# A change to a kernel

A Trainium2 kernel in raw Bass. Each change is traced through the code before it is run; then its result is given, and at the end why.

## The inputs

From the reference program:

~~~python
D_MODEL = 1024
BATCH = 1
SEQ = 512
DEPTH = 2
EPS = 1e-6
HEAD_DIM = 64
Q_BLOCK = 128
LRU_WIDTH = 512
LRU_BLOCKS = 8
LRU_BLOCK = LRU_WIDTH // LRU_BLOCKS
CONV_WIDTH = 4
LRU_C = 8.0
NSA_HEADS = 8
NSA_KV_GROUPS = 2
NSA_HPG = NSA_HEADS // NSA_KV_GROUPS
CMP_LEN = 32
CMP_STRIDE = 16
CMP_HIDDEN = 128
SLC_LEN = 64
SLC_TOPN = 8
WIN = 512
FORCE_SCORE = 1e4
DSA_HEADS = 16
DSA_KV_HEADS = 2
DSA_HPG = DSA_HEADS // DSA_KV_HEADS
IDX_HEADS = 8
IDX_DIM = 64
IDX_TOPK_MAX = 256
D_FF = -(-8 * D_MODEL // (3 * 256)) * 256
NSA_Q = NSA_HEADS * HEAD_DIM
NSA_KV = NSA_KV_GROUPS * HEAD_DIM
IN0_SIZES = (LRU_WIDTH, LRU_WIDTH, NSA_Q, NSA_KV, NSA_KV, NSA_KV, NSA_KV, NSA_KV, NSA_KV, NSA_HEADS * 3)
IN0 = sum(IN0_SIZES)
MIX0 = LRU_WIDTH + NSA_Q
IN1_SIZES = (DSA_HEADS * HEAD_DIM, DSA_KV_HEADS * HEAD_DIM, DSA_KV_HEADS * HEAD_DIM, IDX_HEADS * IDX_DIM, IDX_DIM, IDX_HEADS)
IN1 = sum(IN1_SIZES)
MIX1 = DSA_HEADS * HEAD_DIM
A_WIDTH = D_MODEL // 2
CHUNK = 128
BLOCK = 128
def setup_inputs(seed=0):
    out = dict(first_inputs(seed))
    for name, value in second_inputs(seed + 1).items():
        if name != "x":
            out[name + "_2"] = value
    return out
def setup_inputs(seed=0):
    import zlib
    import numpy as np
    out = dict(_drawn_inputs(seed))
    spreads = {}
    factors = {'l0_norm_mix': 3.32,
     'l0_norm_ffn': 2.95,
     'l0_mod_b': 2.993,
     'l0_conv_b': 4.936,
     'l0_lru_ba': 8.0,
     'l0_lru_bx': 8.0,
     'l0_cmp_pe_k': 7.447,
     'l0_cmp_w1_k': 2.783,
     'l0_cmp_w2_k': 2.684,
     'l1_norm_mix': 3.877,
     'l1_norm_ffn': 2.92,
     'l1_mod_b': 4.042,
     'even_norm_g_2': 3.423,
     'even_b_in_2': 3.221,
     'even_v_ln_g_2': 8.0,
     'even_v_ln_b_2': 8.0,
     'even_b_s_2': 6.364,
     'even_conv_b_2': 3.26,
     'even_conv_ln_g_2': 16.002,
     'even_conv_ln_b_2': 16.433,
     'odd_norm_g_2': 8.0,
     'ffn_norm_g_2': 3.054,
     'ffn_conv_b_2': 3.133,
     'final_norm_g_2': 8.092}
    for name, (base, spread) in spreads.items():
        noise = np.random.default_rng([zlib.crc32(name.encode()), seed]).standard_normal(out[name].shape)
        drawn = base * np.exp(spread * noise) if base else spread * noise
        out[name] = jnp.asarray(drawn.astype(out[name].dtype))
    for name, factor in factors.items():
        out[name] = (out[name] * factor).astype(out[name].dtype)
    return out
~~~

## The kernel

This version passes the check below. Parts that the changes do not touch are left out, as marked.

~~~python
from contextlib import ExitStack
import numpy as np
import concourse.bass as bass
from concourse import mybir
F32 = mybir.dt.float32
F32R = mybir.dt.float32r
ALU = mybir.AluOpType
ACT = mybir.ActivationFunctionType
AX_X = mybir.AxisListType.X
P = 128
D = 1024
T = 512
KB = D // P
QB = T // P
HD = 64
SCALE = HD ** -0.5
EPS = 1e-6
# ... lines 18 to 100 left out
def build(nc, A):
    with ExitStack() as ctx:
        base = (nc.sbuf_base + 63) // 64 * 64
        place = [base]
        def sb(name, shape, dt=F32, at=None):
            size = int(np.prod(shape[1:])) * 4
            where = place[0] if at is None else at
            if at is None:
                place[0] += (size + 63) // 64 * 64
            return nc.alloc_sbuf_tensor_at(name, list(shape), dt, offset=where)
        def sem(name):
            return ctx.enter_context(nc.semaphore(name))
        bank = [ctx.enter_context(nc.psum_tensor(f"bank{n}", [P, 512], F32)) for n in range(8)]
# ... lines 114 to 116 left out
        x = sb("x", [P, KB, T])
        hx = place[0]
        h_hi = sb("h_hi", [P, KB, T], F32R)
        h_lo = sb("h_lo", [P, KB, T], F32R)
        raw = sb("raw", [P, RING, KB * P])
        mx = place[0] + 2 * RING * KB * P * 4
        w_hi = sb("w_hi", [P, RING, KB * P], F32R)
        w_lo = sb("w_lo", [P, RING, KB * P], F32R)
        assert place[0] == mx
        modraw = sb("modraw", [P, 2, KB * P])
        modsum = sb("modsum", [P, SUMS, P])
        cols = sb("cols", [P, N_COLS])
        ident = sb("ident", [P, P])
        ones = sb("ones", [P, P])
# ... lines 131 to 136 stand in the diff
        mask_at = place[0]
        mask = sb("mask", [P, QB, T])
        blocks = sb("blocks", [P, 2, CMP_STRIDE, 64], at=mask_at)
        cmask = sb("cmask", [P, QB, 32])
        stat = sb("stat", [P, 3, 64])
        w_small = sb("w_small", [P, KB, 24])
        wg_hi = sb("wg_hi", [P, KB, 24], F32R)
        wg_lo = sb("wg_lo", [P, KB, 24], F32R)
        gT = sb("gT", [P, T])
        cst = sb("cst", [P, 4, QB, 8])
        vdiag = sb("vdiag", [P, 4, HD])
        small = sb("small", [P, QB, 24])
        gx = place[0]
        g_hi = sb("g_hi", [P, KB, T], F32R)
        g_lo = sb("g_lo", [P, KB, T], F32R)
# ... lines 152 to 156 left out
        def g(name, shape, kib, dt=F32):
            return sb(name, shape, dt, at=gx + int(kib * 1024))
        def v(name, shape, kib):
            return sb(name, shape, at=vx + int(kib * 1024))
        def s(name, shape, kib):
            return sb(name, shape, at=sx + int(kib * 1024))
        first_mods = [sb(f"first_mods{n}", [P, 4, KB * P], at=at)
                      for n, at in enumerate((hx + 16 * 1024, gx, gx + 16 * 1024, vx))]
        sq0 = s("sq0", [P, KB, T], 0)
        sq = s("sq", [P, 2, T], 0)
        acc = s("acc", [P, T], 4)
        acc2 = s("acc2", [P, T], 6)
        rb = s("rb", [P, T], 8)
# ... lines 170 to 174 left out
        yout = g("yout", [P, KB, T], 0)
# ... lines 176 to 194 left out
        sp = sb("sp", [P, 6, LC])
# ... lines 196 to 200 left out
        k1 = sb("k1", [P, T], at=mx)
# ... lines 202 to 214 left out
        diag16 = sb("diag16", [P, 16, P], at=mask_at)
# ... lines 216 to 220 left out
        q3 = sb("q3", [P, KB, T], at=hx)
        k3 = sb("k3", [P, KB, T], at=hx + 16 * 1024)
# ... lines 223 to 242 left out
        lo_ready = sem("lo_ready")
        panel_done = sem("panel_done")
        bank_free = sem("bank_free")
        mod_summed = sem("mod_summed")
        mod_used = sem("mod_used")
        csil_ready = sem("csil_ready")
        squares_ready = sem("squares_ready")
        squares_added = sem("squares_added")
        acc_ready = sem("acc_ready")
        two_added = sem("two_added")
        sums_ready = sem("sums_ready")
# ... lines 254 to 261 stand in the diff
        h_lo_ready = sem("h_lo_ready")
        yout_ready = sem("yout_ready")
        yout_stored = sem("yout_stored")
        silu_ready = sem("silu_ready")
        cgate_ready = sem("cgate_ready")
        prod_ready = sem("prod_ready")
        f_hi_ready = sem("f_hi_ready")
        f_lo_ready = sem("f_lo_ready")
        score_ready = sem("score_ready")
        masked_ready = sem("masked_ready")
        exp_ready = sem("exp_ready")
        pt_done = sem("pt_done")
# ... lines 274 to 351 left out
        one, zero = plain[:, 0:1], plain[:, 1:2]
        H_OF = {0: 0, 1: 1, 2: 2, 3: 3, 5: 4, 7: 5, 8: 6, 9: 7}
        SQ_AT = [KB * (r - (r > 6)) for r in range(12)]
        LAST_BY_PE = (1, 2, 3, 10)
        ADD_AT = [SQ_AT[r] - KB * (r > 0) - sum(q < r for q in LAST_BY_PE) for r in range(12)]
# ... lines 357 to 362 left out
        def gain(r, k):
            if r < 4:
                return gains[:, r * KB + k:r * KB + k + 1]
            if r == 5:
                return gain45[:, k:k + 1]
            return col({4: "final1", 7: "ffn2", 8: "odd", 9: "ffn3", 10: "final2"}[r], k)
        def shift(r, k):
# ... lines 370 to 372 left out
            return zero
# ... lines 374 to 392 left out
                return (ksT, kwT)[br - 1][rows_of(b), 0:n]
            return k1[rows_of(b), 0:n] if run == 1 else k3[rows_of(b), c, 0:n]
        def place_of(pair, b):
            c = pair[1]
            return 2 * c + b
        def v_of(run, pair, b, j):
            _, c, br = pair
            if run == 0:
                return vtok0[:, j, P * (br - 1) + HD * b:P * (br - 1) + HD * b + HD]
            if run == 1:
                return v1t[:, j, HD * b:HD * b + HD]
# ... lines 404 to 409 stand in the diff
        GROUPS = [N_PAIR // size for size in GROUP]
        OT_AT = [sum(GROUPS[:run]) for run in range(3)]
        FIRST_OUT = (4, 0, 0)
        def group_of(run, n):
            return n // GROUP[run]
        def group_ended(run, n):
            return n >= 0 and n % GROUP[run] == GROUP[run] - 1
        def blocks_of(run, n, of):
            i = PAIRS1[n][0]
            both = sorted(TURNS[0] if i in TURNS[0] else TURNS[1])
            assert both[0] == min(PAIRS0[n][0], PAIRS0[n ^ 1][0])
            return of[:, both[0]:both[1] + 1:both[1] - both[0], :]
# ... lines 422 to 428 left out
        def out_block(run, n, of):
            k = FIRST_OUT[run] + (PAIRS0, PAIRS1, PAIRS1)[run][n][1]
            return blocks_of(run, n, of[:, k, :].rearrange("p (i t) -> p i t", i=QB))
# ... lines 432 to 441 left out
        def _(sp_):
            def load_raw(p, slot=None, after=None):
                if after is not None:
                    sp_.wait_ge(lo_ready, after)
                sp_.dma_start(raw[:, p % RING if slot is None else slot, :], A["panels"][p])\
                    .then_inc(raw_landed[p % RING if slot is None else slot], 16)
            def load_pair(m, after):
                sp_.wait_ge(mod_summed, after)
                sp_.dma_start(modraw[:, :, :], A["pairs"][m]).then_inc(mod_landed, 16)
            def load_first(n):
                sp_.dma_start(first_mods[n][:, :, :], A["first"][n]).then_inc(first_landed[n], 16)
            sp_.dma_start(cols[:, :], A["cols"]).then_inc(consts_landed, 16)
            sp_.dma_start(x[:, :, :], A["x"]).then_inc(x_landed, 16)
# ... lines 455 to 460 left out
            sp_.dma_start(modraw[:, :, :], A["pairs"][0]).then_inc(mod_landed, 16)
            for p in range(P_FFN0):
                load_raw(p + RING, after=p + 1)
                if PAIR_AT.get(p, 0) > 0:
                    load_pair(PAIR_AT[p], summed(PAIR_AT[p] - 1))
            with sp_.Fori(0, (MOD_UNTIL - P_FFN0) // 4) as it:
                for j in range(4):
                    p = P_FFN0 + j
                    load_raw(it * 4 + (p + RING), (p + RING) % RING, it * 4 + (p + 1))
                    if p in PAIR_AT:
                        load_pair(it * 2 + PAIR_AT[p], it * 2 + summed(PAIR_AT[p] - 1))
            p_first = MOD_UNTIL + RING
            n = (N_PANELS - p_first) // 4
# ... lines 474 to 479 stand in the diff
        def _(pool):
            def split_lo(p, slot):
                pool.wait_ge(hi_ready, p + 1)
                pool.tensor_tensor(w_lo[:, slot, :], raw[:, slot, :], w_hi[:, slot, :].bitcast(F32), ALU.subtract)\
                    .then_inc(lo_ready, 1)
            def split_from(p0, n):
                if n >= RING:
                    with pool.Fori(0, n // RING) as it:
                        for j in range(RING):
                            split_lo(it * RING + (p0 + j), (p0 + j) % RING)
                for p in range(p0 + n // RING * RING, p0 + n):
                    split_lo(p, p % RING)
            def weights(run, n):
# ... lines 493 to 496 left out
                pool.tensor_tensor(both, both, stat[:, 2, u:u + 2].rearrange("p (b o) -> p b o", o=1)
                                   .broadcast_to((P, 2, w)), ALU.mult).then_inc(weights_ready, 1)
# ... lines 499 to 503 left out
            def recurrence_low(c):
                pool.wait_ge(y_hi, c + 1)
                of = (2, 3, 0, 1)[c]
                pool.tensor_tensor(h_lo[:, of, :], ya[:, of, :], h_hi[:, of, :].bitcast(F32), ALU.subtract).then_inc(y_lo, 1)
# ... lines 508 to 528 left out
            pool.affine_select(out=wsT[:, :, :], in_=wsT[:, :, :], compare_op=ALU.is_ge, fill=0.0, base=0,
                               pattern=[[0, 8], [1, P]], channel_multiplier=-1).then_inc(ws_masked, 1)
            split_from(P_AG, P_TAP + RING - P_AG)
            for p in range(P_TAP + RING, P_OUT2 + RING):
                split_lo(p, p % RING)
                for k in taps_beside(p - RING):
                    pool.wait_ge(tap_made, k)
                    pool.tensor_tensor(cout[:, 1, :], cout[:, 1, :], tapped[:, k % 2, :], ALU.add).then_inc(tap_added, 1)
                    pool.drain()
            split_from(P_OUT2 + RING, P_OUT3 + 2 - P_OUT2 - RING)
            weights(2, 0)
# ... lines 540 to 545 stand in the diff
                pe.matmul(out, w_h, m_h, start=start, stop=False)
                pe.matmul(out, w_h, m_l, start=False, stop=False)
                return pe.matmul(out, w_l, m_h, start=False, stop=stop)
            def first_batch(n):
                pe.wait_ge(first_landed[n], 16)
                if n == 3:
                    pe.wait_ge(first_added, 1)
                for k in range(KB):
                    pe.matmul(FIRST_BANK[n][:, 0:1], first_mods[n][:, 0, P * k:P * k + P], csil[:, k:k + 1],
                              start=(k == 0), stop=(k == KB - 1))
                pe.wait_ge(mod_summed, n + 1)
                for w in range(1, 4):
                    m = pe.matmul(FIRST_BANK[n][:, w:w + 1], modsum[:, w, :], ones[:, 0:1], start=True, stop=True)
                m.then_inc(mod_used, 1)
            def mod_pair(m, summed_value, column, slot):
                pe.wait_ge(mod_summed, summed_value)
                for w in range(2):
                    last = pe.matmul(column(w), modsum[:, slot + w, :], ones[:, 0:1], start=True, stop=True)
                last.then_inc(mod_used, 1)
# ... lines 565 to 619 left out
                            pe.wait_ge(bank_free, q - RING + 1)
                        for k in ks:
                            pe.wait_ge(f_lo_ready, f + k + 1)
                            m = three(bank[at][:, :], w_hi[:, at, P * k:P * k + P], w_lo[:, at, P * k:P * k + P],
                                      m_hi[:, k, :], m_lo[:, k, :], k == 0, k == size - 1)
                        if ks[0]:
                            m.then_inc(panel_done, 1)
                if p < MOD_UNTIL:
                    with_mods(p + 1)
            def with_mods(p):
                if p in PAIR_AT:
# ... lines 631 to 645 stand in the diff
                for j in range(QB):
                    m = pe.matmul(to[:, P * j:P * j + P], root[:, at + j:at + j + 1].broadcast_to((P, P)), ident[:, :],
                                  start=True, stop=True)
                m.then_inc(rstd_ready, 1)
            def rstd(r):
                column_sums(r)
                spread(r, bank[5], QB)
            def column_sums_twice():
                pe.wait_ge(acc_ready, 5)
                for w, of in enumerate((acc, acc2)):
                    for j in range(QB):
                        m = pe.matmul(bank[4][:, QB * w + j:QB * w + j + 1], of[:, P * j:P * j + P], ones[:, 0:1],
                                      start=True, stop=True)
                m.then_inc(sums_ready, 2)
# ... lines 660 to 754 left out
            for n in range(KB // 2):
                pe.wait_ge(two_added, n + 1)
                for j in range(QB):
                    m = pe.matmul(bank[j][:, 0:1], sq0[:, 2 * n, P * j:P * j + P], ones[:, 0:1],
                                  start=(n == 0), stop=(n == KB // 2 - 1))
            m.then_inc(sums_ready, 1)
# ... lines 761 to 932 left out
            def mean_of(n):
                c = DONE_ORDER[n]
                pe.wait_ge(conv_done, n + 1)
                m = pe.matmul(bank[MEAN_BANK][:, :], ones[:, :], cout[:, c, :], start=(n == 0), stop=(n == 3))
# ... lines 937 to 962 left out
            for c in range(4):
                pe.wait_ge(dev_squares, c + 1)
                for j in range(QB - 1):
                    pe.matmul(bank[DEV_BANK[j]][:, 0:1], sq6[:, c, P * j:P * j + P], ones[:, 0:1], start=(c == 0), stop=(c == 3))
            for c in range(4):
                m = pe.matmul(bank[DEV_BANK[QB - 1]][:, 0:1], sq6[:, c, P * QB - P:P * QB], ones[:, 0:1],
                              start=(c == 0), stop=(c == 3))
            m.then_inc(sums_ready, 1)
# ... lines 971 to 998 left out
        def _(act):
            def split_hi(p, slot=None, landed=None):
                if isinstance(p, int):
                    if p >= N_PANELS:
                        return
                    slot, landed = p % RING, 16 * (p // RING + 1)
                act.wait_ge(raw_landed[slot], landed)
                if not isinstance(p, int) or p >= RING:
                    act.wait_ge(panel_done, p - RING + 1)
                act.activation(w_hi[:, slot, :], raw[:, slot, :], ACT.Copy).then_inc(hi_ready, 1)
            def split_hi_loop(it, p):
                split_hi(it * 4 + p, p % RING, it * 16 + 16 * (p // RING + 1))
            def square(r, n, src, scale=1.0):
                if n >= 2:
# ... lines 1013 to 1025 stand in the diff
                        split_hi(3)
                    act.wait_ge(t_ready, KB * H_OF[r] + k + 1)
                    act.activation(h_hi[:, k, :], tn[:, k % 2, :], ACT.Identity, bias=shift(r, k)).then_inc(h_hi_ready, 1)
            def project(p0, r):
# ... lines 1030 to 1037 stand in the diff
                    act.wait_ge(bank_free, p0 + n + 1)
                    act.activation(FOLD_IN[r][0][:, n, :], x[:, n, :], ACT.Copy, scale=gain(r, n)).then_inc(h_hi_ready, 1)
                    if r == 5:
                        square(4, 2 * n, x[:, n, :])
                        square(4, 2 * n + 1, x[:, n, :], gain(4, n))
                    else:
                        square(r, n, x[:, n, :])
                    split_hi(p0 + n + RING)
            def ffn(layer, p0, r):
                f, p = FC * layer, p0
                for part, size in enumerate(PARTS):
                    with act.Fori(0, size // 2) as it:
                        for a in range(2):
# ... lines 1051 to 1060 left out
                            act.activation(DOWN_FROM[layer][0][:, it * 2 + a, :], prod[:, a, :], ACT.Copy).then_inc(f_hi_ready, 1)
# ... lines 1062 to 1073 left out
            def exponentials(run, n):
                w = P * ((PAIRS0, PAIRS1, PAIRS1)[run][n][0] + 1)
                for b in range(2):
# ... lines 1077 to 1079 left out
                    act.activation(row, row, ACT.Exp, bias=stat[:, 0, u % 64:u % 64 + 1], scale=-1.0,
                                   accum_out=stat[:, 1, u % 64:u % 64 + 1]).then_inc(exp_ready, 1)
            def attention(run):
                pairs_, at = (PAIRS0, PAIRS1, PAIRS1)[run], N_PAIR * run
                def copy_even(n):
# ... lines 1085 to 1088 left out
                    act.activation(probT[:, 2 * (n % 2), 0:w], bank[2][:, 0:w], ACT.Copy).then_inc(pt_even, 1)
                    if odd_by_scalar(run, n):
                        act.wait_ge(pt_done, 2 * (at + n) + 2)
                        act.activation(probT[:, 2 * (n % 2) + 1, 0:w], bank[3][:, 0:w], ACT.Copy).then_inc(pt_odd, 1)
                def recurrence_high(c):
                    act.wait_ge(y_ready, c + 1)
                    of = (2, 3, 0, 1)[c]
                    act.activation(h_hi[:, of, :], ya[:, of, :], ACT.Copy).then_inc(y_hi, 1)
                def out_high(n):
                    act.wait_ge(pv_done, at + n + 1)
                    act.activation(out_block(run, n, OUT_IN[run][0]),
                                   group_bank(run, n)[:, 0:2 * P].rearrange("p (i t) -> p i t", i=2), ACT.Copy)\
# ... lines 1101 to 1115 left out
            act.dma_start(ident[:, :], A["ident"]).then_inc(consts_landed, 16)
# ... lines 1117 to 1119 left out
            act.activation(sp[:, 1, :], sp[:, 0, :], ACT.Exp, scale=-1.0).then_inc(spexp, 1)
# ... lines 1121 to 1125 left out
            act.wait_ge(sums_ready, 1)
            for j in range(QB):
                m = act.activation(root[:, j:j + 1], bank[j][:, 0:1], ACT.Sqrt, bias=EPS, scale=1.0 / D)
            m.then_inc(root_ready, 1)
            act.dma_start(lruw[:, :, :, :], A["lruw"]).then_inc(lru_landed, 16)
            h_high(0)
            act.dma_start(peT[:, :, :], A["pe"]).then_inc(pe_landed, 16)
            act.dma_start(w2[:, :, :], A["w2"]).then_inc(w1_landed, 16)
            act.wait_ge(mod_used, BATCHES)
            act.dma_start(w1[:, :, :, :], A["w1"]).then_inc(w1_landed, 16)
            act.dma_start(w_small[:, :, 0:24], A["w_gates"]).then_inc(small_landed, 16)
            act.dma_start(cmask[:, :, :], A["cmask"]).then_inc(cmask_landed, 16)
            def copy_out(p):
# ... lines 1139 to 1147 left out
                act.activation(out, bank[p % RING][:, :], ACT.Copy).then_inc(bank_free, 1)
# ... lines 1149 to 1152 left out
            def lru_sigmoids(c):
                act.wait_ge(lgate_done, c + 1)
                act.activation(rt[:, c, 0:T], bank[4][:, :], ACT.Sigmoid, bias=col("ba", c)).then_inc(lsig_ready, 1)
                act.activation(inp[:, c, :], bank[5][:, :], ACT.Sigmoid, bias=col("bx", c)).then_inc(lsig_ready, 1)
            def lru_decays(cs):
                for c in cs:
# ... lines 1159 to 1161 left out
                    act.activation(decay[:, c % 2, :], rt[:, c, 0:T], ACT.Exp, scale=sp[:, 2, c:c + 1]).then_inc(ldecay_ready, 1)
                for c in cs:
                    act.wait_ge(ldecay_ready, c + 1)
                    act.activation(rt[:, c, 0:T], rt[:, c, 0:T], ACT.Tanh, scale=sp[:, 5, c:c + 1]).then_inc(ltanh_ready, 1)
                for c in cs:
                    act.wait_ge(ltanh_ready, c + 1)
                    act.activation(rt[:, c, 0:T], rt[:, c, 0:T], ACT.Sqrt).then_inc(lsqrt_ready, 1)
            for p in range(P_OUT0):
                if p == 2:
                    act.wait_ge(small_landed, 16)
                    act.activation(wg_hi[:, :, :], w_small[:, :, :], ACT.Copy).then_inc(gate_split, 1)
# ... lines 1173 to 1179 left out
                elif p == 7:
                    hidden_gelu(1)
                    act.dma_start(mask[:, :, :], A["causal"]).then_inc(masks_landed, 16)
# ... lines 1183 to 1186 left out
                elif p == 12:
                    act.wait_ge(cmax_ready, 1)
                    act.activation(cprob[:, :, :, :], cprob[:, :, :, :], ACT.Exp, scale=SCALE).then_inc(cexp_ready, 1)
# ... lines 1190 to 1192 left out
                elif p == 15:
                    act.wait_ge(cpt_done, 1)
                    for half in range(2):
                        act.activation(cpT[:, half, :, :], bank[4 + half][:, :].rearrange("p (i t) -> p i t", i=QB), ACT.Copy)\
# ... lines 1197 to 1217 left out
            def index_relu(n):
# ... lines 1219 to 1225 left out
                act.activation(row, bank[4 + n % 4][:, 0:P * (i + 1)], ACT.Relu, scale=IDX_SCALE).then_inc(relu_ready, 1)
                if n >= IDX_HEADS:
                    act.drain()
                    act.activation(row, row, ACT.Copy, scale=small[:, i, hh:hh + 1]).then_inc(idx_scaled, 1)
            for n in range(IDX_HEADS):
                index_relu(n)
            for p in range(P_Q1, P_OUT1):
                act.wait_ge(panel_done, p + 1)
                act.activation(q1[:, p - P_Q1, :] if p < P_K1 else k1[:, :], bank[p % RING][:, :], ACT.Copy).then_inc(bank_free, 1)
# ... lines 1235 to 1239 left out
            act.dma_start(wsT[:, :, :], A["wsT"]).then_inc(layer2_landed, 16)
            act.dma_start(rows[:, :, :], A["rows"]).then_inc(layer2_landed, 16)
            act.dma_start(bs[:, :, :], A["bs"]).then_inc(layer2_landed, 16)
# ... lines 1243 to 1248 left out
            act.activation(root[:, 3 * QB:4 * QB], root[:, 2 * QB:3 * QB], ACT.Sqrt, bias=EPS, scale=1.0 / D)\
                .then_inc(root_ready, 1)
            act.wait_ge(rstd_ready, 5)
            act.activation(rb4[:, :], bank[5][:, :], ACT.Copy).then_inc(rb4_ready, 1)
            def make_taps(p):
                for k in taps_beside(p):
# ... lines 1255 to 1258 left out
                    act.activation(tapped[:, k % 2, :], pad[:, 1, k:k + T], ACT.Copy, scale=col("cconv", 4 * k + 1))\
                        .then_inc(tap_made, 1)
            for c in range(4):
# ... lines 1262 to 1268 left out
                act.activation(sg[:, c % 2, :], bank[p % RING][:, :], ACT.Sigmoid, bias=col("bgg", c)).then_inc(sg_ready, 1)
                split_hi(p + RING)
                make_taps(p)
                if c == 1:
                    for k in range(PE_TAPS):
                        m = act.activation(diag(k), ident[:, :], ACT.Copy, scale=col("cconv", 4 * k + 3))
# ... lines 1275 to 1282 left out
            act.activation(lnst[:, :, 8:9], lnst[:, :, 7:8], ACT.Sqrt, bias=EPS).then_inc(vstd_ready, 1)
            act.wait_ge(pe_taps_done, 1)
            act.activation(cout[:, 3, :], bank[PE_TAP_BANK][:, :], ACT.Copy).then_inc(chunk3_ready, 1)
# ... lines 1286 to 1289 left out
            for c in range(4):
                act.wait_ge(bank_free, P_U + c + 1)
                act.activation(u2[:, c, :], u2[:, c, :], ACT.Gelu_apprx_tanh, bias=col("bu", c)).then_inc(u_ready, 1)
            for c in range(4):
                act.wait_ge(y_ready, LC + c + 1)
                act.activation(h_hi[:, c, :], ysp[:, c % 2, :], ACT.Copy).then_inc(y_hi, 1)
# ... lines 1296 to 1298 left out
            act.wait_ge(sums_ready, 7)
            for j in range(QB):
                m = act.activation(root[:, j:j + 1], bank[DEV_BANK[j]][:, 0:1], ACT.Sqrt, bias=EPS, scale=1.0 / 512)
            m.then_inc(root_ready, 1)
            for c in range(4):
                act.wait_ge(cn_ready, c + 1)
                act.activation(h_hi[:, 4 + c, :], ysp[:, c % 2, :], ACT.Silu, bias=col("clnb", c))
                act.activation(ysp[:, c % 2, :], ysp[:, c % 2, :], ACT.Silu, bias=col("clnb", c)).then_inc(y_hi, 1)
            project_folded(P_OUT2, 7)
            act.dma_start(rope[:, :, :], A["rope"]).then_inc(rope_landed, 16)
            act.dma_start(mask[:, :, :], A["dilated"]).then_inc(masks_landed, 16)
            take_root(7)
            ffn(2, P_FFN2, 7)
            for p in range(P_Q3, P_V3):
# ... lines 1313 to 1318 left out
                for half in range(4):
                    of = half ^ 1
                    m = act.activation(rot[32 * half:32 * half + 32, n % 2, :], bank[p % RING][32 * of:32 * of + 32, :],
                                       ACT.Copy)
                m.then_inc(rot_copied, 1)
                if n == 0:
                    take_root(8)
                split_hi(p + RING)
            for p in range(P_V3, P_OUT3):
                if p == P_OUT3 - 2:
                    exponentials(2, 0)
                split_hi(p + RING)
            attention(2)
            project_folded(P_OUT3, 9)
# ... lines 1333 to 1340 stand in the diff
        def _(dve):
            MUL, ADD, SUB = ALU.mult, ALU.add, ALU.subtract
            def panel_ready(p):
                dve.wait_ge(panel_done, p + 1)
            def copy_out(p, out):
                panel_ready(p)
                dve.tensor_copy(out, bank[p % RING][:, :]).then_inc(bank_free, 1)
            def tokens_of(p, half):
                return bank[p % RING + half][:, :].rearrange("p (j n) -> p j n", j=2)
            def copy_tokens(p, out, at, times=None):
                panel_ready(p + 1)
                for half in range(2):
# ... lines 1353 to 1355 left out
                    else:
                        each = times[:, 2 * half:2 * half + 2].rearrange("p (j o) -> p j o", o=1)
                        dve.tensor_tensor(to, tokens_of(p, half), each.broadcast_to((P, 2, 2 * P)), MUL)\
                            .then_inc(bank_free, 1)
            def add_square(r, n, into=None):
                into, first_of = (acc, 1) if into is None else (into, 2)
                dve.wait_ge(squares_ready, SQ_AT[r] + n + 1)
                if n < first_of:
                    dve.tensor_copy(into[:, :], sq[:, n % 2, :]).then_inc(squares_added, 1)
                else:
                    dve.drain()
                    dve.tensor_tensor(into[:, :], into[:, :], sq[:, n % 2, :], ADD).then_inc(squares_added, 1)
            def acc_done():
                dve.drain()
                dve.sem_inc(acc_ready, 1)
            def invert_root(r):
                dve.wait_ge(root_ready, r + 1)
                dve.reciprocal(root[:, QB:2 * QB], root[:, 0:QB]).then_inc(inverse_ready, 1)
# ... lines 1374 to 1386 stand in the diff
                dve.wait_ge(root_ready, 5)
                once, ratio, both = (root[:, QB * w:QB * w + QB] for w in (1, 2, 5))
                dve.reciprocal(once, root[:, 0:QB]).then_inc(inverse_ready, 1)
                dve.drain()
                dve.tensor_tensor(ratio, bank[4][:, QB:2 * QB], once, MUL)
                dve.drain()
                dve.tensor_tensor(ratio, ratio, once, MUL).then_inc(scaled_ready, 1)
                dve.wait_ge(root_ready, 6)
                dve.reciprocal(root[:, 4 * QB:5 * QB], root[:, 3 * QB:4 * QB])
                dve.drain()
                dve.tensor_tensor(both, root[:, 4 * QB:5 * QB], once, MUL).then_inc(inverse_ready, 1)
                dve.wait_ge(rstd_ready, 6)
            def norm_h(r, after_rstd=None):
# ... lines 1400 to 1403 left out
                def low(k):
                    dve.wait_ge(h_hi_ready, at + k + 1)
                    dve.scalar_tensor_tensor(out=h_lo[:, k, :], in0=tn[:, k % 2, :], scalar=shift(r, k),
                                             in1=h_hi[:, k, :].bitcast(F32), op0=ADD, op1=SUB).then_inc(h_lo_ready, 1)
                for k in range(KB):
                    dve.drain()
                    dve.scalar_tensor_tensor(out=tn[:, k % 2, :], in0=x[:, k, :], scalar=gain(r, k), in1=bank[5][:, :],
# ... lines 1411 to 1417 left out
            def add_x(p, n, scale_by):
                panel_ready(p)
                dve.scalar_tensor_tensor(out=x[:, n, :], in0=bank[p % RING][:, :], scalar=scale_by, in1=x[:, n, :],
                                         op0=MUL, op1=ADD).then_inc(bank_free, 1)
# ... lines 1422 to 1431 left out
            def project_folded(layer, p0, r, is_ffn=False):
                to_hi, to_lo = FOLD_IN[r]
                dve.drain()
                def behind(n):
                    dve.wait_ge(h_hi_ready, KB * H_OF[r] + n + 1)
                    dve.drain()
                    dve.scalar_tensor_tensor(out=to_lo[:, n, :], in0=x[:, n, :], scalar=gain(r, n),
                                             in1=to_hi[:, n, :].bitcast(F32), op0=MUL, op1=SUB).then_inc(h_lo_ready, 1)
                    if r == 5:
                        add_square(4, 2 * n, acc)
# ... lines 1442 to 1452 left out
            def conv3(layer, it, p, tap, out, n_col):
# ... lines 1454 to 1459 left out
                dve.tensor_tensor(bank[slot][:, :], bank[slot][:, :], rb[:, :], MUL)
                dve.drain()
                dve.tensor_scalar(out, bank[slot][:, :], w(name[0], (TAPS_FFN - 1) * 2 * FC + at),
                                  w(name[1], at), MUL, ADD)
                for back in range(1, TAPS_FFN):
                    dve.drain()
                    m = dve.scalar_tensor_tensor(out=out[:, back:T], in0=bank[slot][:, 0:T - back],
                                                 scalar=w(name[0], (TAPS_FFN - 1 - back) * 2 * FC + at),
                                                 in1=out[:, back:T], op0=MUL, op1=ADD)
                return m
            def ffn(layer, p0, r):
                f, p = FC * layer, p0
                to_hi, to_lo = DOWN_FROM[layer]
                if layer >= 2:
                    invert_root(r)
                    dve.wait_ge(rstd_ready, r + 1)
                    dve.tensor_copy(rb[:, :], bank[5][:, :])
# ... lines 1477 to 1516 left out
            def masked(run, n, b):
# ... lines 1518 to 1522 left out
                dve.tensor_tensor_reduce(row_of(n, b, w), score_bank(run, n, b)[:, 0:w], mask[:, i, 0:w],
                                         -SCALE, HIGHEST, ADD, ALU.min, stat[:, 0, u % 64:u % 64 + 1])\
# ... lines 1525 to 1537 left out
            def attention(run, beside=None, times=0):
# ... lines 1539 to 1553 left out
                for n in range(N_PAIR):
# ... lines 1555 to 1566 left out
                    if run == 0 and n in STEP_AT:
                        beside(STEP_AT.index(n))
# ... lines 1569 to 1579 left out
            def add_mods(a, b):
                dve.wait_ge(mod_used, pairs_used(b))
                at = COLS["modb"]
                dve.tensor_tensor(modv[:, a:b], MODBANK[:, a:b], cols[:, at + a:at + b], ADD)
                dve.drain()
            def set_gains(r):
                at = (r // 2) * MOD + (1 if r % 2 == 0 else 4) * KB
                own = COLS[("g0mix", "g0ffn", "g1mix", "g1ffn")[r]]
                dve.scalar_tensor_tensor(out=gains[:, KB * r:KB * r + KB], in0=modv[:, at:at + KB], scalar=1.0,
                                         in1=cols[:, own:own + KB], op0=ADD, op1=MUL)
                dve.drain()
            def weighted(blocks_, n, to, used, between=None):
# ... lines 1592 to 1594 left out
                for k in range(1, KB):
# ... lines 1596 to 1600 left out
                    m = dve.scalar_tensor_tensor(out=part if k < KB - 1 else to, in0=w[:, :, k, :], scalar=csil[:, k:k + 1],
                                                 in1=part, op0=MUL, op1=ADD)
# ... lines 1603 to 1607 left out
            def sum_pair(m, landed, used):
                dve.wait_ge(mod_landed, landed)
                at = 2 * (m % 2)
                weighted(modraw[:, :, :], 2, modsum[:, at:at + 2, :], used)
            def sum_in_steps(n):
                m, k = PAIR_AT[IN_ATTENTION[n // KB]], n % KB
                w = modraw[:, :, P * k:P * k + P]
# ... lines 1615 to 1620 left out
                else:
                    dve.drain()
                    to = modsum[:, sum_slot(m):sum_slot(m) + 2, :]
                    last = dve.scalar_tensor_tensor(out=to if k == KB - 1 else part, in0=w, scalar=csil[:, k:k + 1],
                                                    in1=part, op0=MUL, op1=ADD)
                    if k == KB - 1:
                        last.then_inc(mod_summed, 1)
# ... lines 1628 to 1631 left out
            dve.memset(ones[:, :], 1.0)
            dve.memset(plain[:, 0:1], 1.0)
            dve.memset(plain[:, 1:2], 0.0)
# ... lines 1635 to 1642 left out
            dve.tensor_scalar(sp[:, 2, :], sp[:, 1, :], 2.0, None, ADD)
# ... lines 1644 to 1651 left out
            for odd in (15, 13, 11, 9, 7, 5, 3):
                dve.drain()
                dve.scalar_tensor_tensor(out=sp[:, 4, :], in0=sp[:, 4, :], scalar=1.0 / odd, in1=sp[:, 3, :],
                                         op0=ADD, op1=MUL)
            dve.drain()
            dve.scalar_tensor_tensor(out=sp[:, 4, :], in0=sp[:, 4, :], scalar=1.0, in1=sp[:, 2, :], op0=ADD, op1=MUL)
            dve.tensor_scalar(sp[:, 3, :], lam, -1.0, 0.0, MUL, ALU.max)
            dve.drain()
            dve.scalar_tensor_tensor(out=sp[:, 5, :], in0=sp[:, 4, :], scalar=2.0, in1=sp[:, 3, :], op0=MUL, op1=ADD)
# ... lines 1661 to 1669 left out
            def first_h(n):
                dve.wait_ge(mod_used, n + 1)
                dve.tensor_tensor(by_part(modv[:, 0:2 * KB], n), FIRST_BANK[n][:, 0:4].rearrange("p (w k) -> p w k", w=2),
                                  by_part(cols[:, COLS["modb"]:COLS["modb"] + 2 * KB], n), ADD).then_inc(first_added, 1)
                dve.drain()
                at = COLS["g0mix"] + 2 * n
                dve.scalar_tensor_tensor(out=gains[:, 2 * n:2 * n + 2], in0=modv[:, KB + 2 * n:KB + 2 * n + 2], scalar=1.0,
                                         in1=cols[:, at:at + 2], op0=ADD, op1=MUL)
                if n == 0:
                    dve.wait_ge(rstd_ready, 1)
                dve.drain()
                for k in (2 * n, 2 * n + 1):
                    dve.scalar_tensor_tensor(out=tn[:, k % 2, :], in0=x[:, k, :], scalar=gain(0, k), in1=bank[5][:, :],
                                             op0=MUL, op1=MUL).then_inc(t_ready, 1)
                dve.drain()
                for k in (2 * n, 2 * n + 1):
                    dve.wait_ge(h_hi_ready, k + 1)
                    dve.scalar_tensor_tensor(out=h_lo[:, k, :], in0=tn[:, k % 2, :], scalar=shift(0, k),
                                             in1=h_hi[:, k, :].bitcast(F32), op0=ADD, op1=SUB).then_inc(h_lo_ready, 1)
# ... lines 1689 to 1699 left out
            def lru_conv(c):
                dve.drain()
                dve.tensor_scalar(xc[:, c, :], axp[:, c, 0:T], col("lconv", c), col("lconvb", c), MUL, ADD)
                for k in range(1, TAPS_LRU):
                    dve.drain()
                    m = dve.scalar_tensor_tensor(out=xc[:, c, :], in0=axp[:, c, k:k + T], scalar=col("lconv", LC * k + c),
                                                 in1=xc[:, c, :], op0=MUL, op1=ADD)
                m.then_inc(conv_ready, 1)
            def lru_scan(c):
# ... lines 1709 to 1716 left out
                dve.scalar_tensor_tensor(out=inp[:, c, 1:T], in0=a[:, 1:T], scalar=1.0, in1=inp[:, c, 1:T],
                                         op0=ADD, op1=MUL)
                dve.drain()
                dve.tensor_tensor_scan(xc[:, c, :], a, inp[:, c, :], 0.0, MUL, ADD).then_inc(scanned, 1)
# ... lines 1721 to 1724 left out
            def lay_blocks(kv):
                dve.wait_ge(panel_done, kv + 1)
                for gr in range(2):
                    rows_ = slice(HD * gr, HD * gr + HD)
                    runs = bank[kv][rows_, :].rearrange("p (n l) -> p l n", l=CMP_STRIDE)
                    for run in range(2):
                        to = slice(HD * run, HD * run + HD)
                        pos = peT[rows_, kv, CMP_STRIDE * run:CMP_STRIDE * run + CMP_STRIDE].rearrange("p (l o) -> p l o", o=1)
                        m = dve.tensor_tensor(blocks[to, kv, :, 32 * gr:32 * gr + NCMP], runs[:, :, run:run + NCMP],
                                              pos.broadcast_to((HD, CMP_STRIDE, NCMP)), ADD)
# ... lines 1735 to 1737 left out
            def per_head(column):
                return column.rearrange("p i h -> p (i h)").rearrange("p (h o) -> p h o", o=1).broadcast_to((P, QB * 8, 32))
# ... lines 1740 to 1754 left out
            def compressed_max():
                dve.wait_ge(cmask_landed, 16)
                dve.wait_ge(cs_done, 1)
                for i in range(QB):
                    m = dve.tensor_tensor(
                        cprob[:, i, :, :],
                        bank[4 + i // 2][:, 256 * (i % 2):256 * (i % 2) + 256].rearrange("p (h n) -> p h n", n=32),
                        cmask[:, i:i + 1, :].broadcast_to((P, 8, 32)), ADD)
# ... lines 1763 to 1769 left out
            def compressed_factors():
                dve.wait_ge(cexp_ready, 1)
                dve.tensor_reduce(total.rearrange("p i h -> p (i h)"), heads, AX_X, ADD)
# ... lines 1773 to 1850 left out
            for n in range(IDX_HEADS):
# ... lines 1852 to 1856 left out
                dve.scalar_tensor_tensor(out=score, in0=irel[:, n % 4, 0:w], scalar=small[:, i, hh:hh + 1],
                                         in1=mask[:, i, 0:w] if hh == 0 else score, op0=MUL, op1=ADD)\
# ... lines 1859 to 1880 left out
            dve.tensor_copy(rb[:, :], bank[6][:, :])
            both_inverse = root[:, 5 * QB:6 * QB]
            def norm_x(k):
                dve.scalar_tensor_tensor(out=x[:, k, :], in0=x[:, k, :], scalar=gain(4, k), in1=rb4[:, :],
# ... lines 1885 to 1890 left out
            def conv_taps(n, chunks):
                for _n in range(n):
# ... lines 1893 to 1904 left out
                    if k == 0 or (c, k) == (3, PE_TAPS):
                        dve.tensor_scalar(part, pad[:, c, k:k + T], col("cconv", 4 * k + c), col("cconvb", c), MUL, ADD)
                        continue
                    whole = k == TAPS_CONV - 1 and c != 3
                    m = dve.scalar_tensor_tensor(out=cout[:, c, :] if whole else part, in0=pad[:, c, k:k + T],
                                                 scalar=col("cconv", 4 * k + c), in1=part, op0=MUL, op1=ADD)
                    if k == TAPS_CONV - 1:
                        if c == 3:
# ... lines 1913 to 1915 left out
                            m = dve.tensor_tensor(cout[:, 3, :], cout[:, 3, :], part, ADD)
                        m.then_inc(conv_done, 1)
                        done.append(c)
            for c in range(4):
# ... lines 1920 to 1922 left out
                dve.tensor_tensor(bank[(p + 1) % RING][:, :], bank[(p + 1) % RING][:, :], rb[:, :], MUL).then_inc(gate_scaled, 1)
                dve.tensor_tensor(bank[p % RING][:, :], bank[p % RING][:, :], rb[:, :], MUL)
                dve.drain()
                dve.wait_ge(sg_ready, c + 1)
                dve.scalar_tensor_tensor(out=pad[:, c, TAPS_CONV - 1:], in0=bank[p % RING][:, :], scalar=col("bga", c),
                                         in1=sg[:, c % 2, :], op0=ADD, op1=MUL)
                dve.drain()
                dve.sem_inc(bank_free, 2)
                if c == 1:
                    dve.tensor_scalar(cout[:, 1, :], pad[:, 1, 0:T], col("cconv", 1), col("cconvb", 1), MUL, ADD)\
                        .then_inc(pad_ready, 1)
                conv_taps((11, 11, 11, 9)[c], (0, 2) if c >= 2 else (0,))
            for p in (P_V2, P_V2 + 2):
                at = P * (p - P_V2)
                panel_ready(p + 1)
                for j in range(QB):
                    m = dve.scalar_tensor_tensor(out=v2t[:, j, at:at + 2 * P], in0=tokens_of(p, j // 2)[:, j % 2, :],
                                                 scalar=both_inverse[:, j:j + 1], in1=rows[:, 0, at:at + 2 * P],
                                                 op0=MUL, op1=ADD)
# ... lines 1942 to 1961 left out
            for j in range(QB):
                dve.scalar_tensor_tensor(out=v2t[:, j, :], in0=v2t[:, j, :], scalar=lnst[:, j, 9:10], in1=rows[:, 2, :],
                                         op0=MUL, op1=ADD)
# ... lines 1965 to 1967 left out
            for c in range(4):
                panel_ready(P_U + c)
                dve.tensor_tensor(u2[:, c, :], bank[(P_U + c) % RING][:, :], rb[:, :], MUL).then_inc(bank_free, 1)
# ... lines 1971 to 1975 left out
            for c in range(4):
# ... lines 1977 to 1979 left out
                dve.tensor_tensor(ysp[:, c % 2, :].rearrange("p (j t) -> p j t", j=QB),
                                  bank[(P_U + c) % RING][:, :].rearrange("p (j t) -> p j t", j=QB),
                                  bs[:, c:c + 1, :].broadcast_to((P, QB, P)), ADD).then_inc(bias_added, 1)
# ... lines 1983 to 2000 left out
            for c in range(4):
                dve.scalar_tensor_tensor(out=cout[:, c, :], in0=bank[MEAN_BANK][:, :], scalar=-1.0 / 512, in1=cout[:, c, :],
                                         op0=MUL, op1=ADD).then_inc(centred, 1)
# ... lines 2004 to 2008 left out
            dve.wait_ge(rstd_ready, 7)
# ... lines 2010 to 2025 left out
            dve.wait_ge(rstd_ready, 9)
# ... lines 2027 to 2031 left out
            def rotate(n):
# ... lines 2033 to 2036 left out
                dve.tensor_tensor(out, out, rot2[:, :], ADD)
# ... lines 2038 to 2043 left out
                    rotate(n - 1)
            copy_tokens(P_V3, v3t, 0, root[:, QB:2 * QB])
            rotate(2 * KB - 1)
            dve.drain()
            dve.sem_inc(rot_done, 1)
            for p in range(P_V3 + 2, P_OUT3, 2):
                if p == P_OUT3 - 2:
                    masked(2, 0, 0)
                    masked(2, 0, 1)
                    invert(2, 0)
                copy_tokens(p, v3t, P * (p - P_V3), root[:, QB:2 * QB])
            attention(2)
# ... lines 2056 to 2062 stand in the diff
    kb, nb = w.shape[0] // P, w.shape[1] // P
    out = np.zeros((nb, P, KB, P), np.float32)
    out[:, :, 0:kb] = w.reshape(kb, P, nb, P).transpose(2, 1, 0, 3)
    return out.reshape(nb, P, KB * P)
def pairs(w, n_pairs):
    return np.ascontiguousarray(w.reshape(w.shape[0], 2, n_pairs, HD).transpose(0, 2, 1, 3).reshape(w.shape[0], -1))
def rows_by_pairs(w, n_pairs):
    return pairs(w.T, n_pairs).T
def ffn_panels(wg, wu, wd):
    g, u, out, at = panel_arrays(wg), panel_arrays(wu), [], 0
    for size in PARTS:
        both = np.stack([g[at:at + size], u[at:at + size]], axis=1).reshape(2 * size, P, KB * P)
# ... lines 2075 to 2077 left out
def laid_out(a):
# ... lines 2079 to 2141 left out
    out["rows"] = np.broadcast_to(rows, (P, 3, 512))
    bs = f["even_b_s_2"][0].reshape(4, 2, 1, P)
    out["bs"] = np.broadcast_to(bs, (4, 2, HD, P)).transpose(1, 2, 0, 3).reshape(P, 4, P)
# ... lines 2145 to 2162 left out
def kernel(**inputs):
# ... lines 2164 to 2167 left out
    A = {k: nc.dram_tensor(f"in_{k}", list(v.shape), mybir.dt.from_np(v.dtype), kind="ExternalInput").ap()
         for k, v in arrays.items()}
    A["out"] = nc.dram_tensor("out_0", [KB, P, T], F32, kind="ExternalOutput").ap()
    build(nc, A)
# ... lines 2172 to 2174 left out
~~~

## The check

Each version is built for the chip and then run in the instruction-level simulator with its race detector on. The run must end, and the outputs must be finite and agree with the reference within bounds. A version can fail by a data race, a semaphore race, a deadlock, NaN or inf, wrong values, a read of memory that it has not written, or a refusal by the build. The simulator fills memory that was never written with NaN and refuses most reads of bytes that still belong to an earlier tile.

## Change 1, to the kernel above

~~~diff
--- before.py
+++ after.py
@@ -131,6 +131,7 @@
         modv = sb("modv", [P, 2 * MOD])
         gains = sb("gains", [P, 4 * KB])
         plain = sb("plain", [P, 2])
+        spare = sb("spare", [P, 1])
         csil = sb("csil", [P, KB])
         root = sb("root", [P, 6 * QB])
         gain45 = sb("gain45", [P, KB])
@@ -254,8 +255,8 @@
         root_ready = sem("root_ready")
         inverse_ready = sem("inverse_ready")
         scaled_ready = sem("scaled_ready")
-        seven_ready = sem("seven_ready")
-        eight_ready = sem("eight_ready")
+        rb_copied = sem("rb_copied")
+        yout_scaled = sem("yout_scaled")
         rstd_ready = sem("rstd_ready")
         t_ready = sem("t_ready")
         h_hi_ready = sem("h_hi_ready")
@@ -404,6 +405,7 @@
             at = HD * place_of(pair, b)
             return v3t[:, j, at:at + HD]
         EARLY = (0, 2)
+        BY_POOL = 2
         INDEX = [(i, c) for i in reversed(range(1, QB)) for c in range(IDX_HEADS // 2)]
         FIRST_INDEX = IDX_HEADS // 2
         GROUP = (4, 2, 2)
@@ -474,6 +476,9 @@
             with sp_.Fori(0, n) as it:
                 for j in range(4):
                     load_raw(it * 4 + (p_first + j), (p_first + j) % RING, it * 4 + (p_first + j - RING + 1))
+            for k in range(BY_POOL):
+                sp_.wait_ge(yout_scaled, k + 1)
+                sp_.dma_start(A["out"][k], yout[:, k, :]).then_inc(yout_stored, 16)
             for p in range(p_first + 4 * n, N_PANELS):
                 load_raw(p, after=p - RING + 1)
         @block.gpsimd
@@ -540,6 +545,9 @@
             split_from(P_OUT3 + 2, 2)
             attention(2)
             split_from(P_OUT3 + RING, N_PANELS - P_OUT3 - RING)
+            pool.wait_ge(rb_copied, 1)
+            for k in range(BY_POOL):
+                pool.tensor_tensor(yout[:, k, :], modraw[:, k, 0:T], rb[:, :], ALU.mult).then_inc(yout_scaled, 1)
         @block.tensor
         def _(pe):
             def three(out, w_h, w_l, m_h, m_l, start, stop):
@@ -631,15 +639,17 @@
                     m = PAIR_AT[p]
                     mod_pair(m, summed(m), lambda w: mod_column(MOD_FIRST + 2 * m + w), sum_slot(m))
             def column_sums(r):
+                last = r in LAST_BY_PE
                 pe.wait_ge(acc_ready, r - (r > 6))
+                if last:
+                    pe.matmul(bank[4][:, 0:QB], ones[:, :], zero.broadcast_to((P, QB)), start=True, stop=False)
                 for j in range(QB):
-                    m = pe.matmul(bank[4][:, j:j + 1], acc[:, P * j:P * j + P], ones[:, 0:1], start=True, stop=True)
-                if r in LAST_BY_PE:
-                    m.then_inc(seven_ready, 1)
+                    m = pe.matmul(bank[4][:, j:j + 1], acc[:, P * j:P * j + P], ones[:, 0:1], start=not last, stop=not last)
+                if last:
                     pe.wait_ge(squares_ready, SQ_AT[r] + KB)
                     for j in range(QB):
-                        m = pe.matmul(bank[6][:, j:j + 1], sq[:, (KB - 1) % 2, P * j:P * j + P], ones[:, 0:1],
-                                      start=True, stop=True)
+                        m = pe.matmul(bank[4][:, j:j + 1], sq[:, (KB - 1) % 2, P * j:P * j + P], ones[:, 0:1],
+                                      start=False, stop=j == QB - 1)
                 m.then_inc(sums_ready, 1)
             def spread(r, to, at):
                 pe.wait_ge(inverse_ready, r + 1)
@@ -1013,13 +1023,8 @@
                     act.wait_ge(squares_added, ADD_AT[r] + n - 1)
                 act.activation(sq[:, n % 2, :], src, ACT.Square, scale=scale).then_inc(squares_ready, 1)
             def take_root(r, width=D):
-                of = bank[4][:, 0:QB]
-                if r in LAST_BY_PE:
-                    act.wait_ge(eight_ready, LAST_BY_PE.index(r) + 1)
-                    of = root[:, 3 * QB:4 * QB]
-                else:
-                    act.wait_ge(sums_ready, r + 1)
-                act.activation(root[:, 0:QB], of, ACT.Sqrt, bias=EPS, scale=1.0 / width).then_inc(root_ready, 1)
+                act.wait_ge(sums_ready, r + 1)
+                act.activation(root[:, 0:QB], bank[4][:, 0:QB], ACT.Sqrt, bias=EPS, scale=1.0 / width).then_inc(root_ready, 1)
             def h_high(r):
                 for k in range(KB):
                     if r == 0 and k == 4:
@@ -1030,8 +1035,12 @@
                 for n in range(KB):
                     if n < KB - 1:
                         split_hi(p0 + n + RING)
+                    if n == KB - 1:
+                        act.activation(spare[:, :], plain[:, 0:1], ACT.Sqrt)
                     act.wait_ge(bank_free, p0 + n + 1)
                     square(r, n, x[:, n, :])
+                    if r == 10 and n < BY_POOL:
+                        act.activation(modraw[:, n, 0:T], x[:, n, :], ACT.Copy, scale=gain(10, n))
                 split_hi(p0 + KB - 1 + RING)
             def project_folded(p0, r):
                 for n in range(KB):
@@ -1333,8 +1342,10 @@
             take_root(9)
             ffn(3, P_FFN3, 9)
             take_root(10)
-            for k in range(KB):
-                act.wait_ge(yout_ready, k + 1)
+            act.wait_ge(rstd_ready, 11)
+            act.activation(rb[:, :], bank[5][:, :], ACT.Copy).then_inc(rb_copied, 1)
+            for k in range(BY_POOL, KB):
+                act.wait_ge(yout_ready, k - BY_POOL + 1)
                 act.dma_start(A["out"][k], yout[:, k, :]).then_inc(yout_stored, 16)
             act.wait_ge(yout_stored, 16 * KB)
         @block.vector
@@ -1374,13 +1385,6 @@
             def rstd(r):
                 if r not in LAST_BY_PE:
                     acc_done()
-                else:
-                    dve.wait_ge(seven_ready, LAST_BY_PE.index(r) + 1)
-                    dve.tensor_copy(root[:, 2 * QB:3 * QB], bank[4][:, 0:QB])
-                    dve.drain()
-                    dve.wait_ge(sums_ready, r + 1)
-                    dve.tensor_tensor(root[:, 3 * QB:4 * QB], bank[6][:, 0:QB], root[:, 2 * QB:3 * QB], ADD)\
-                        .then_inc(eight_ready, 1)
                 invert_root(r)
                 dve.wait_ge(rstd_ready, r + 1)
             def rstd_twice():
@@ -2056,7 +2060,7 @@
             project_folded(3, P_OUT3, 9)
             ffn(3, P_FFN3, 9)
             rstd(10)
-            for k in range(KB):
+            for k in range(BY_POOL, KB):
                 dve.scalar_tensor_tensor(out=yout[:, k, :], in0=x[:, k, :], scalar=gain(10, k), in1=bank[5][:, :],
                                          op0=MUL, op1=MUL).then_inc(yout_ready, 1)
 def panel_arrays(w):
~~~

### Trace

1. The hunks, in order.
- H1: new SBUF tensor `spare` [P,1], 64 bytes of placement.
- H2: semaphores `seven_ready`, `eight_ready` become `rb_copied`, `yout_scaled`.
- H3: `BY_POOL = 2`.
- H4: SP waits `yout_scaled` and stores `yout[:, 0..1]` to `A["out"][0..1]`, between the panel loop and the leftover panel loads.
- H5: Pool waits `rb_copied`, writes `yout[:, k]` = `modraw[:, k, 0:T]` × `rb`.
- H6: `column_sums` for r in (1,2,3,10): a zero matmul into `bank[4][:, 0:4]`, then `acc` and `sq[:,1]` sums accumulate there; `bank[6]` is dropped.
- H7: `take_root` always waits `sums_ready` and reads `bank[4]`.
- H8: ACT `project`: a Sqrt into `spare` at n = 7; for r = 10, n = 0, 1, `modraw[:, n, 0:T]` = x × gain.
- H9: ACT copies `bank[5]` to `rb`, stores chunks 2..7.
- H10: DVE `rstd` loses its two waits, the copy and the add.
- H11: DVE scales chunks 2..7 only.

2. H6, accumulation. For r = 1: `pe.matmul(bank[4][:, 0:QB], ones[:, :], zero.broadcast_to((P, QB)), start=True, stop=False)` writes 0 to columns 0..3 on 128 partitions. The Trainium skill (PSUM — Partial Sum Buffer) states that a first matmul clears the bank's bits and sets those it writes, and that later ones add where the bit is set. Columns 0, 1, 2, 3 each add the `acc` sum, then the `sq[:, 1]` sum (KB−1 = 7, slot 1). No other `start=True` into bank 4 lies between them in the function. Columns 0..2 get no `stop`, and that flag has no effect on the data. The sum equals the old `bank[4]` + `bank[6]`. `zero` is `plain[:, 1:2]`, memset by DVE at the start; the PE read follows `pe.wait_ge(acc_ready, ...)`, raised far later by DVE. The operand is fp32 in SBUF, like `ones`.

3. H6/H7/H10, removed waits. Removed: DVE on `seven_ready` and on `sums_ready`, ACT on `eight_ready`. ACT now waits `sums_ready >= r+1`: 2, 3, 4, 11. The increment sits on the last matmul, one per call as before, so the counts stay. DVE keeps `invert_root`: `dve.wait_ge(root_ready, r + 1)`, which follows the matmuls through ACT. Does the next PE write of bank 4 pass ACT's read? `spread` waits `inverse_ready`, which follows `root_ready`. This suspicion closes.

4. H8, `spare`. Written at each `project` call, never read. Input `plain[:, 0:1]` = 1.0, Sqrt is finite. Successive writes have semaphore round trips between them.

5. H8, `modraw`. Shape [P, 2, 1024]; slots 0, 1 and columns 0:512 are in range. The read of `x[:, n]` follows `act.wait_ge(bank_free, p0 + n + 1)`. The write carries no increment of its own. Pool waits `rb_copied`, incremented by a much later ACT instruction, which itself waits `rstd_ready` 11; that chain passes through `squares_ready` of n = 7, issued after both writes. The last `load_pair` into `modraw` belongs to panels before `MOD_UNTIL`, consumed under `mod_summed`. Whether `ffn(3, ...)` calls `project` with r = 10 is in lines left out; the diff's `take_root(10)` and `SQ_AT[10]` point that way.

6. H4, position on SP. The new waits stand before `for p in range(p_first + 4 * n, N_PANELS): load_raw(...)`. If (N_PANELS − p_first) % 4 is nonzero, SP would wait for `yout_scaled` before loading the last panels, while Pool reaches its new lines only after `split_from(..., N_PANELS - ...)`, which needs those panels: a cycle. With remainder 0 the loop is empty. N_PANELS and MOD_UNTIL are defined in lines left out, so this stays open.

7. H5/H9, counts. `yout_scaled` 1, 2 gates chunks 0, 1. `yout_ready` runs 1..6 for k = 2..7; ACT waits `k - BY_POOL + 1`: k = 2 → 1, k = 5 → 4, k = 7 → 6. `yout_stored` gains 2 × 16 from SP and 6 × 16 from ACT = 128 = `16 * KB`, only the full total is waited. The counts agree. Pool's operands `modraw`, `rb`, `yout` are all SBUF, legal for GpSimd.

8. H9, `rb` overwritten. Earlier readers are DVE's `conv3` lines in layer 3, which precede the down projection and so `rstd_ready` 11. `rb` sits at sx+8 KiB, apart from `sq` and `acc`. Ordered.

9. H9 against H11, bank 5. ACT: `act.wait_ge(rstd_ready, 11)`, then `act.activation(rb[:, :], bank[5][:, :], ACT.Copy)`. DVE: `rstd(10)` ends in `dve.wait_ge(rstd_ready, r + 1)` = 11, and its next instruction is `scalar_tensor_tensor(out=yout[:, 2, :], ..., in1=bank[5][:, :])`, followed by five more. One increment, from `spread`'s last matmul, releases both engines. Is there a wait between them? DVE does not wait on `rb_copied`; only Pool does. ACT waits on `yout_ready` only after its copy. Both read all 128 partitions and all 512 columns of bank 5. The Trainium skill (PSUM — Partial Sum Buffer) states that two different engines on one bank × quadrant collide, a ScalarE read with a VectorE read included, and that colliding readers get wrong data. The passing code kept such readers apart: after `rstd_ready` 5 ACT copies `bank[5]` to `rb4`, while DVE takes `bank[6]` and reads `rb4`. In the old ending ACT touched no PSUM. So the ACT read and the DVE reads of bank 5 are unordered, and they start from the same increment.

10. Weighing. Steps 2 to 5, 7 and 8 close. Step 6 is a possible deadlock that would arrive earlier, but it depends on a constant not printed and cannot carry the verdict. Step 9 rests on printed lines alone: no ordering exists between the ScalarE copy and the VectorE reads of bank 5 on any schedule. The forecast is a PSUM bank conflict on bank 5 at the final norm, reported as a data race; a pass needs the detector to let two readers of one bank overlap.

Verdict before the run: it fails with a data race (chance of passing: 22 in 100).

### Result

The version failed with a data race.

~~~text
PsumBankConflict: PSUM bank conflict (core 0): Activation READ(bank5) and the earlier DVE READ(bank5) both use PSUM bank 5, partitions 0-31, and nothing orders them: the earlier instruction is DVE instruction #2260 and engine Activation is only synchronized with DVE instructions through #2254.
Prior Instruction I-18869 : DVE TensorScalarPtr out=[dt.float32@yout_94_set+3584:[[4096, 128], [1, 512]]] in=[dt.float32@x_49_set+3584:[[4096, 128], [1, 512]], dt.float32@cols_57_set+715:[[716, 128], [1, 1]], dt.float32@bank5_set:[[512, 128], [1, 512]]] op0=AluOpType.mult reverse0=False op1=AluOpType.mult reverse1=False apply_transpose=False is_tensor_scalar_addr=False is_scalar_tensor_tensor=True is_tensor_tensor_scan=False negate_second_output=False  update:S[yout_ready]++1
Current Instruction I-14103 : ACT Activation wait:S[rstd_ready]>=11 out=[dt.float32@rb_88_set:[[512, 128], [1, 512]]] in=[dt.float32@bank5_set:[[512, 128], [1, 512]], 0, 1, 0] func=ActivationFunctionType.Copy  update:S[rb_copied]++1
~~~

## Trying a fix

Step 9 found this fault: ACT's copy into rb (I-14103) and DVE's scaling at offset 3584 = 7 × 512, so k = 7 (#2260), both read bank5. ACT knows DVE only through #2254; #2255 to #2260 are k = 2..7. DVE must wait for rb_copied.

~~~diff
--- before.py
+++ after.py
@@ -2061,4 +2061,5 @@
             ffn(3, P_FFN3, 9)
             rstd(10)
+            dve.wait_ge(rb_copied, 1)
             for k in range(BY_POOL, KB):
                 dve.scalar_tensor_tensor(out=yout[:, k, :], in0=x[:, k, :], scalar=gain(10, k), in1=bank[5][:, :],
~~~

The copy's completion raises rb_copied to 1, so all six DVE reads of bank5 follow it. No cycle arises: the copy needs rstd_ready 11, which needs DVE only up to invert_root. Pool and DVE wait on the same single increment without consuming it. The remaining risk is Pool's scaling and SP's two stores, which the stopped run may not have reached; step 6's panels must have landed already for the final norm to run. Chance of passing: 90 in 100.

The patched version passed the check.

The run confirms that the added wait clears the conflict, and the rest of the change passes with it; the patched version was not run on a chip. It cures the fault and gives up only the overlap of ACT's copy with DVE's six scalings. That #2255 to #2260 are those six is likely from the count. The forecast's word on step 6's panels leans on the left-out body of `ffn`.

## Why change 1 failed

The rule comes from the Trainium skill (PSUM — Partial Sum Buffer): two engines on one bank × quadrant at the same time collide, read against read included. Before the change, ACT's ending after `take_root(10)` only issued DMAs from `yout`, so DVE was the sole reader of bank 5. On a chip an overlap raises `PSUM_COLLISION` and readers mostly get wrong data, so this is harm (not run on a chip).

The trace in hindsight. Step 9 decided it and holds. The deadlock doubt of step 6 rested on left-out constants; the patched version keeps the same SP waits and its run ends, so the cycle does not arise. Step 5's assumption that `project` runs with r = 10, also left out, is borne out by that version's agreeing outputs. Step 8's place for `rb` ("sx+8 KiB") matches `s("rb", [P, T], 8)`, but its ordering claim leaned on partly left-out `conv3` and `ffn` lines. Step 9's remark on `rb4` and `bank[6]` fits the printed copies, but the call of `rstd_twice`, whose last wait is `rstd_ready` 6, stands in left-out lines.

To carry over. When a change adds an access to a PSUM bank on one engine, check that a chain of waits orders it against every access that another engine makes to the same bank × quadrant; two reads on different engines need that order just as a write and a read do.
